# A change to a kernel

A Trainium2 kernel in Tile for eight cores. Each change is traced through the code before it is run; then its result is given, and at the end why.

## The inputs

From the reference program:

~~~python
D_MODEL = 2048
BATCH = 1
SEQ = 256
DEPTH = 2
HEAD_DIM = 128
Q_BLOCK = 128
NORM_EPS = 1e-6
FOX_HEADS = 8
FOX_W = FOX_HEADS * HEAD_DIM
DIFF_HEADS = 4
DIFF_V_DIM = 2 * HEAD_DIM
DIFF_QK_W = DIFF_HEADS * 2 * HEAD_DIM
DIFF_V_W = DIFF_HEADS * DIFF_V_DIM
MLA_HEADS = 8
MLA_Q_RANK = 512
MLA_KV_RANK = 512
MLA_NOPE = 128
MLA_ROPE = 64
MLA_V = 128
ROPE_THETA = 10000.0
MOBA_HEADS = 8
MOBA_W = MOBA_HEADS * HEAD_DIM
MOBA_BLOCK = 256
MOBA_TOPK = 3
MOBA_Q_CHUNK = 16
MEM_LEN = 256
XATTN_HEADS = 4
XATTN_DIM = 128
XATTN_W = XATTN_HEADS * XATTN_DIM
FFN_DIM = 4 * D_MODEL
AB_IN = 3 * FOX_W + FOX_HEADS + 2 * DIFF_QK_W + DIFF_V_W
AB_OUT = FOX_W + DIFF_V_W
CD_IN = MLA_Q_RANK + MLA_KV_RANK + MLA_ROPE + 3 * MOBA_W
CD_OUT = MLA_HEADS * MLA_V + MOBA_W
N_EVEN = (DEPTH + 1) // 2
N_ODD = DEPTH // 2
kernel_name = 'hybrid_fox_diff_mla_moba_trunk'
_drawn_inputs = setup_float32
def setup_float32(seed: int = 0) -> dict:
    key = jax.random.key(0)
    ks = jax.random.split(key, 20)
    nrm = lambda k, shp, sc: jax.random.normal(k, shp, jnp.float32) * sc
    gain = lambda k, shp: 1.0 + 0.02 * jax.random.normal(k, shp, jnp.float32)
    return {
        'x': nrm(ks[0], (BATCH, SEQ, D_MODEL), 1.0),
        'mem': nrm(ks[1], (BATCH, MEM_LEN, D_MODEL), 1.0),
        'mem_norm': gain(ks[2], (D_MODEL,)),
        'mem_wkv': nrm(ks[3], (D_MODEL, 2 * XATTN_W), D_MODEL ** -0.5),
        'norms': gain(ks[4], (DEPTH, 6, D_MODEL)),
        'xattn_wq': nrm(ks[5], (DEPTH, D_MODEL, XATTN_W), D_MODEL ** -0.5),
        'xattn_wo': nrm(ks[6], (DEPTH, XATTN_W, D_MODEL), XATTN_W ** -0.5),
        'ffn_w1': nrm(ks[7], (DEPTH, D_MODEL, FFN_DIM), D_MODEL ** -0.5),
        'ffn_w2': nrm(ks[8], (DEPTH, FFN_DIM, D_MODEL), FFN_DIM ** -0.5),
        'ab_w_in': nrm(ks[9], (N_EVEN, D_MODEL, AB_IN), D_MODEL ** -0.5),
        'ab_w_out': nrm(ks[10], (N_EVEN, AB_OUT, D_MODEL), AB_OUT ** -0.5),
        'fox_b_f': 2.0 + 0.1 * jax.random.normal(ks[11], (N_EVEN, FOX_HEADS), jnp.float32),
        'diff_lambda': nrm(ks[12], (N_EVEN, 4, HEAD_DIM), 0.1),
        'diff_subln': gain(ks[13], (N_EVEN, DIFF_V_DIM)),
        'cd_w_in': nrm(ks[14], (N_ODD, D_MODEL, CD_IN), D_MODEL ** -0.5),
        'cd_w_out': nrm(ks[15], (N_ODD, CD_OUT, D_MODEL), CD_OUT ** -0.5),
        'mla_q_norm': gain(ks[16], (N_ODD, MLA_Q_RANK)),
        'mla_kv_norm': gain(ks[17], (N_ODD, MLA_KV_RANK)),
        'mla_w_uq': nrm(ks[18], (N_ODD, MLA_Q_RANK, MLA_HEADS * (MLA_NOPE + MLA_ROPE)), MLA_Q_RANK ** -0.5),
        'mla_w_ukv': nrm(ks[19], (N_ODD, MLA_KV_RANK, MLA_HEADS * (MLA_NOPE + MLA_V)), MLA_KV_RANK ** -0.5),
    }
def setup_float32(seed=0):
    import zlib
    import numpy as np
    out = dict(_drawn_inputs(seed))
    spreads = {}
    factors = {'fox_b_f': 27.16, 'diff_subln': 4.027, 'mla_q_norm': 8.0, 'mla_kv_norm': 8.0}
    for name, (base, spread) in spreads.items():
        noise = np.random.default_rng([zlib.crc32(name.encode()), seed]).standard_normal(out[name].shape)
        drawn = base * np.exp(spread * noise) if base else spread * noise
        out[name] = __import__('jax').numpy.asarray(drawn.astype(out[name].dtype))
    for name, factor in factors.items():
        out[name] = (out[name] * factor).astype(out[name].dtype)
    return out
def setup_inputs():
    return {k: jnp.asarray(v).astype(jnp.bfloat16) for k, v in setup_float32(0).items()}
~~~

## The kernel

This version passes the check below. Parts that the changes do not touch are left out, as marked.

~~~python
import collections
import contextlib
import math
import ml_dtypes
import numpy as np
import concourse.bass as bass
from concourse import mybir
BF = mybir.dt.bfloat16
FH = mybir.dt.float16
F32 = mybir.dt.float32
ALU = mybir.AluOpType
AF = mybir.ActivationFunctionType
AX = mybir.AxisListType.X
EIGHT = ("core_a", "core_b", "hbm")
GROUPS = [list(range(8))]
NEG = -1e30
LAM_INIT = 0.8 - 0.6 * math.exp(0.0)
SCALE = 128.0 ** -0.5
MLA_SCALE = 192.0 ** -0.5
EPS = 1e-6
CT = 128
NCH = 256 // CT
TS = CT // 8
def input_shard_spec():
    return {
        "mem_wkv": (None, EIGHT),
        "ffn_w1": (None, None, EIGHT),
        "ffn_w2": (None, EIGHT, None),
        "ab_w_out": (None, EIGHT, None),
    }
def _tables():
# ... lines 32 to 34 left out
    def alibi(slope):
        return np.where(keep, -slope * np.abs(rel), NEG)
    bias = np.zeros((8, 128, 768), np.float32)
# ... lines 38 to 53 left out
    fold = np.tile(np.eye(64, dtype=np.float32), (2, 2))
# ... lines 55 to 62 left out
def kernel(tc, ins, outs):
    nc = tc.nc
    V, S, G, T, D = nc.vector, nc.scalar, nc.gpsimd, nc.tensor, nc.sync
# ... lines 66 to 71 left out
    pid = D.partition_id()
    with contextlib.ExitStack() as es:
        cp = es.enter_context(tc.sbuf_pool(name="const", bufs=1))
        wp = es.enter_context(tc.sbuf_pool(name="wts", bufs=1))
        ap = es.enter_context(tc.sbuf_pool(name="act", bufs=1))
        kp = es.enter_context(tc.sbuf_pool(name="work", bufs=1))
        pp = es.enter_context(tc.psum_pool(name="psum", bufs=1))
        def mmps(c, shape, dtype=F32):
            return pp.tile(shape, dtype, name="mm", tag=f"mm{c}", bufs=2)
        def chps(c, shape, dtype=F32):
            return pp.tile(shape, dtype, name="ch", tag=f"ch{c}", bufs=2)
        def first_last(i, n):
            return dict(start=i == 0, stop=i == n - 1)
        clk = {"pe": 0.0, "act": 0.0, "dve": 0.0, "dma": 0.0}
        GAP = {"pe": 0.0, "act": 0.06, "dve": 0.06, "dma": 0.0}
        recent = collections.deque()
        class Thread:
            t, e, bulk, stage, wait, side = 0.0, "dve", False, 0, None, False
        cur = [None]
        def spend(e, cost):
            th = cur[0]
            if th is None:
                return
            end = max(clk[e], th.t + (GAP[e] if th.e == e else 0.17)) + cost
            clk[e] = end
            if not th.side:
                th.t, th.e = end, e
        class Engine:
            def __init__(self, real, e):
                self.real, self.e = real, e
            def __getattr__(self, name):
                fn = getattr(self.real, name)
                def call(out, *args, **kw):
                    ops = [out] + [x for x in args if isinstance(x, bass.AP)]
                    n = max(math.prod(x.shape[1:]) for x in ops)
                    if self.e == "act":
                        spend("act", max(0.11, 0.05 + n * 0.00083))
                    else:
                        half = all(x.dtype != F32 for x in ops)
                        spend("dve", 0.065 + n * (0.0005 if half else 0.00105))
                    return fn(out, *args, **kw)
                return call
        V, S = Engine(nc.vector, "dve"), Engine(nc.scalar, "act")
        @contextlib.contextmanager
        def aside():
            cur[0].side = True
            yield
            cur[0].side = False
        def mm(o, lhsT, rhs, **flags):
            n = math.prod(o.shape[1:]) * (4 if rhs.dtype == F32 else 1)
            while recent and recent[0][0] < clk["pe"] - 3.4:
                recent.popleft()
            warm = sum(x[1] for x in recent) > 3060
            spend("pe", max(0.027, n / (1950.0 if warm else 1200.0)))
            recent.append((clk["pe"], n))
            T.matmul(o, lhsT, rhs, **flags)
        def tr(o, x, eye):
            spend("pe", 0.055)
            T.transpose(o, x, eye)
        def at(t):
            cur[0].t = max(cur[0].t, t)
        done = {}
        def finished(key):
            done[key] = cur[0].t
        def until(key):
            if key not in done:
                cur[0].wait = key
                yield
            at(done[key])
        threads = []
        def spawn(g, t=0.0, bulk=False, stage=0):
            th = Thread()
            th.g, th.t, th.bulk, th.stage = g, t, bulk, stage
            threads.append(th)
        def interleave():
            while threads:
                free = [th for th in threads if th.wait is None or th.wait in done]
                now = [th for th in free if th.t <= clk["pe"] + (0 if th.bulk else 0.25)]
                th = min(now, key=lambda x: (x.bulk, x.stage)) if now else min(free, key=lambda x: x.t)
                th.wait = None
                cur[0] = th
                try:
                    next(th.g)
                except StopIteration:
                    threads.remove(th)
                cur[0] = None
        chain = []
        depth = [4]
        def wload(dst, src):
            one = D.dma_start(out=dst, in_=src)
            if len(chain) >= depth[0]:
                tc.add_manual_dep(
                    one.ins, chain[-depth[0]].name,
                    mybir.DependencyInfo(mybir.DependencyClass.Sync, mybir.DependencyReason.DATA), reason="pace",
                )
            chain.append(one.ins)
            nbytes = 2 * math.prod(dst.shape)
            clk["dma"] = max(clk["dma"], clk["pe"]) + nbytes / 330e3 * (2 if dst.shape[-1] < 256 else 1)
        epsb = cp.tile([128, 1], F32, name="epsb")
        V.memset(epsb[:], EPS)
        zero = cp.tile([128, 1], F32, name="zero")
        V.memset(zero[:], 0.0)
        nc.scalar.preload_act_table_set("natural_log_exp_and_others")
        cb = cp.tile([128, 256], BF, name="cb")
        D.dma_start(out=cb[:], in_=d_cb[:, :])
        ident, fold = cb[:, 0:128], cb[:, 128:256]
        def rows(name, src, tag):
            t = wp.tile([NCH * TS, 2048], BF, name=name, tag=tag)
            v = src.rearrange("(c q) d -> c q d", c=NCH)
            for c in range(NCH):
                D.dma_start(out=t[c * TS:(c + 1) * TS, :], in_=v[c, bass.ds(pid * TS, TS), :])
            return t
        xr = rows("xr", ins["x"][0], "wx2")
        gr = [kp.tile([128, 128], BF, name=f"gr{i}") for i in range(2)]
        nrows = ins["norms"].rearrange("l n (j p) -> (l n j) p", p=128)
        V.memset(gr[1][:], 0.0)
        D.dma_start(out=gr[0][:], in_=nrows[0:128, :])
        consts = cp.tile([128, 4, 128], BF, name="consts")
# ... lines 190 to 192 left out
        onesf = cp.tile([128, 1], F32, name="onesf")
        V.memset(onesf[:], 1.0)
        identh = cp.tile([128, 128], FH, name="identh")
        V.tensor_copy(identh[:], ident)
        wab = ins["ab_w_in"][0].rearrange("(j p) n -> p j n", p=128)
        off = pid * 256 + (pid // 4) * 2056
        wqk = wp.tile([128, 16, 2, 256], BF, name="wqk0", tag="wa")
        wv = wp.tile([128, 16, 264], BF, name="wv0", tag="wb")
        wload(wv[:, :, 256:264], wab[:, :, 3072:3080])
        cf = cp.tile([128, 384], F32, name="cf")
        tri, rope = cf[:, 0:128], cf[:, 128:384]
        tb = cp.tile([128, 3, 256], BF, name="tb")
        sc = cp.tile([128, 32], F32, name="sc")
        bfb = cp.tile([128, 8], BF, name="bfb")
        for g in range(4):
            k = slice(4 * g, 4 * g + 4)
            wload(wqk[:, k, 0, :], wab[:, k, bass.ds(off, 256)])
            wload(wqk[:, k, 1, :], wab[:, k, bass.ds(off + 1024, 256)])
            wload(wv[:, k, 0:256], wab[:, k, bass.ds(off + 2048, 256)])
            if g == 1:
                D.dma_start(out=bfb[:], in_=ins["fox_b_f"][0:1, :].to_broadcast([128, 8]))
                D.dma_start(out=sc[:], in_=d_scal[bass.ds(pid * 128, 128), :])
                D.dma_start(out=cf[:, 0:128], in_=d_cf[:, 0:128])
        D.dma_start(out=tb[:].rearrange("p a k -> p (a k)"), in_=d_bias[bass.ds(pid * 128, 128), :])
        memr = rows("memr", ins["mem"][0], "wy1")
        D.dma_start(out=gr[1][0:64, :], in_=nrows[128:192, :])
        D.dma_start(out=gr[1][64:80, :], in_=ins["mem_norm"].rearrange("(j p) -> j p", p=128))
        D.dma_start(out=gr[1][80:84, :], in_=ins["mla_q_norm"].rearrange("a (j p) -> (a j) p", p=128))
        D.dma_start(out=gr[1][84:88, :], in_=ins["mla_kv_norm"].rearrange("a (j p) -> (a j) p", p=128))
        D.dma_start(out=gr[1][88:90, :], in_=ins["diff_subln"].rearrange("a (j p) -> (a j) p", p=128))
        lamt = kp.tile([128, 512], BF, name="lamt", tag="sb0")
        D.dma_start(out=lamt[:], in_=ins["diff_lambda"].rearrange("a f d -> a (f d)").to_broadcast([128, 512]))
        D.dma_start(out=cf[:, 128:384], in_=d_cf[:, 128:384])
        wo0 = wp.tile([128, 2, 2048], BF, name="wo0", tag="wout")
        wmk = wp.tile([128, 16, 128], BF, name="wmk")
        for g in range(4):
            k = slice(4 * g, 4 * g + 4)
            wload(wmk[:, k], ins["mem_wkv"].rearrange("(j p) n -> p j n", p=128)[:, k])
        def load_wo(t, rows_):
            for j in range(2):
                for n in (slice(0, 1024), slice(1024, 2048)):
                    wload(t[:, j, n], rows_(j)[:, n])
        load_wo(wo0, lambda j: ins["ab_w_out"][0, j * 128:(j + 1) * 128, :])
        wxq, wxo, w1, w2 = [], [[], []], [], []
        def load_xq(l):
            if l == 0:
                big = wp.tile([128, 12, 512], BF, name="wxqa", tag="wx1")
                rest = wp.tile([128, 4, 512], BF, name="wxqb", tag="wx2")
                wxq.append([big[:, k] for k in range(12)] + [rest[:, k] for k in range(4)])
                parts = [big[:, 2 * g:2 * g + 2] for g in range(6)] + [rest[:, 2 * g:2 * g + 2] for g in range(2)]
            else:
                t = wp.tile([128, 16, 512], BF, name="wxq1", tag="wa")
                wxq.append([t[:, k] for k in range(16)])
                parts = [t[:, 2 * g:2 * g + 2] for g in range(8)]
            src = ins["xattn_wq"][l].rearrange("(j p) n -> p j n", p=128)
            for g in range(8):
                wload(parts[g], src[:, 2 * g:2 * g + 2, :])
        def load_xo(l, rows_):
            for j in rows_:
                wxo[l].append(j)
                r = len(wxo[l]) - 1
                for n in (slice(0, 1024), slice(1024, 2048)):
                    wload(j[:, n], ins["xattn_wo"][l, r * 128:(r + 1) * 128, n])
        def load_w1(l):
            t = wp.tile([128, 16, 1024], BF, name=f"w1_{l}", tag="w1")
            src = ins["ffn_w1"][l].rearrange("(j p) n -> p j n", p=128)
            for g in range(16):
                wload(t[:, g, :], src[:, g, :])
            w1.append(t)
        def load_w2(l):
            if l == 0:
                parts = [wp.tile([128, 4, 2048], BF, name="w2a0", tag="wa")]
            else:
                parts = [wp.tile([128, 3, 2048], BF, name="w2a1", tag="wx1"),
                         wp.tile([128, 1, 2048], BF, name="w2d1", tag="wy1")]
            parts += [wp.tile([128, 2, 2048], BF, name=f"w2{t}{l}", tag=f"w{t}") for t in "bc"]
            rows_ = [t[:, k] for t in parts for k in range(t.shape[1])]
            for g in range(16):
                n = slice((g % 2) * 1024, (g % 2 + 1) * 1024)
                wload(rows_[g // 2][:, n], ins["ffn_w2"][l, (g // 2) * 128:(g // 2 + 1) * 128, n])
            w2.append(rows_)
        gt = cp.tile([128, 218], BF, name="gt")
        def gains(i):
            p0 = chps(0, [128, 128], BF)
            tr(p0[:], gr[i][:], ident)
            n = 128 if i == 0 else 90
            V.tensor_copy(gt[:, 128 * i:128 * i + n], p0[:, 0:n])
        def gcol(i):
            return gt[:, 16 * i:16 * i + 16].unsqueeze(2).to_broadcast([128, 16, TS])
        def rsq(dst, src, n, power=-0.5, bias=epsb):
            tmp = kp.tile([128, n], F32, name="lnt", tag=f"lnt{n}", bufs=2)
            S.activation(tmp[:], src, AF.Ln, bias=bias[:])
            S.activation(dst, tmp[:], AF.Exp, scale=power)
        def small(name, c, dtype=F32, bufs=1):
            return kp.tile([128, 16, TS], dtype, name=name, tag=f"{name}{c}", bufs=bufs)
        def meansq(c, src, beside=None):
            sq = small("sq", c, BF)
            S.activation(sq[:], src, AF.Square)
            if beside is not None:
                with aside():
                    beside()
            yield
            st = chps(c, [128, TS])
            for j in range(16):
                mm(st[:], c2048, sq[:, j, :], **first_last(j, 16))
            return st
        def rinv(c, src, extra=None, beside=None):
            st = yield from meansq(c, src, beside)
            if extra is not None:
                t = kp.tile([128, TS], F32, name="msx", tag=f"msx{c}")
                V.tensor_tensor(t[:], st[:], extra[:], ALU.add)
                st = t
            r = kp.tile([128, TS], F32, name="r", tag=f"r{c}", bufs=2)
            rsq(r[:], st[:], TS, bias=epsb if extra is None else zero)
            return r[:].unsqueeze(1).to_broadcast([128, 16, TS])
        H = [None] * NCH
        E4 = [None] * NCH
        def gained(c, gi):
            hg = small("hgh", c, FH)
            V.tensor_tensor(hg[:], H[c][:], gcol(gi), ALU.mult)
            return hg
        def norm(c, src, gi):
            hg = small("hg", c)
            r = yield from rinv(c, src, None, lambda: V.tensor_tensor(hg[:], src, gcol(gi), ALU.mult))
            u = small("u", c, FH, bufs=2)
            V.tensor_tensor(u[:], hg[:], r, ALU.mult)
            return u
        def eps_unscaled(c):
            st = yield from meansq(c, H[c][:])
            ms = kp.tile([128, TS], F32, name="ms", tag=f"ms{c}")
            V.tensor_scalar(ms[:], st[:], EPS, None, ALU.add)
            e4 = kp.tile([128, TS], F32, name="e4", tag=f"e4{c}")
            V.scalar_tensor_tensor(e4[:], ms[:], EPS, ms[:], ALU.mult, ALU.mult)
            return e4
        def update(c, y, gi, extra=None):
            yg = small("yg", c)
            r = yield from rinv(c, y, extra, lambda: V.tensor_tensor(yg[:], y, gcol(gi), ALU.mult))
            yield
            V.tensor_tensor(yg[:], yg[:], r, ALU.mult)
            h = small("h", c, bufs=2)
            V.tensor_tensor(h[:], H[c][:], yg[:], ALU.add)
            H[c] = h
        UA = ap.tile([128, NCH, 8, 16 * TS], FH, name="UA")
        RA = ap.tile([128, NCH, 8, 16 * TS], FH, name="RA")
        LA = ap.tile([128, NCH, 8, CT], FH, name="LA")
        MB = ap.tile([128, 8, 256], FH, name="MB")
        MU_ = [LA[:].rearrange("p c r f -> p (c r f)").rearrange("p (r f) -> p r f", r=8), MB[:]]
        memK = ap.tile([128, 8, 256], FH, name="memK")
        opened = []
        sent = [0]
        def exchange(c, dst, src, **pat):
            cc = opened[0]
            sem = cc.sems[sent[0]]
            sent[0] += 1
            inc = cc.remote_dma_broadcast_einops(dst, src, remote_sem=sem, **pat)
            cc.wait_inc(sem, inc, acquire=[dst])
            th = cur[0]
            cost = 2 * math.prod(dst.shape) / 360e3
            busy = clk["dma"] > th.t
            clk["dma"] = max(clk["dma"], th.t) + cost
            th.t, th.e = th.t + 0.7 + (1.3 if busy else 0) + cost + 0.3, "dma"
        def send_u(c, u, t=None):
            t = UA[:, c] if t is None else t
            exchange(c, t, u[:].rearrange("p j t -> p (j t)"), repeat="R p f -> S p R f")
            return t.rearrange("p r (j t) -> p j r t", t=TS)
        def contiguous(c, U):
            t = kp.tile([128, 16, CT], FH, name="Uc", tag=f"yp{c}")
            for g in range(4):
                k = slice(4 * g, 4 * g + 4)
                with aside():
                    V.tensor_copy(t[:, k, :].rearrange("p j (r t) -> p j r t", t=TS), U[:, k])
            return t
        def project_out(c, w, X, nk, dtype=FH):
            yp = kp.tile([128, 8, 16, TS], dtype, name="yp", tag=f"yp{c}")
            for g in range(4):
                y = mmps(c, [128, 4, CT])
                for j in range(4):
                    for k in range(nk):
                        mm(y[:, j, :], w[k][:, (4 * g + j) * 128:(4 * g + j + 1) * 128], X[:, k, :],
                                 **first_last(j * nk + k, 4 * nk))
                    if nk == 8 or j == 3:
                        yield
                dst, src = yp[:, :, 4 * g:4 * g + 4, :], y[:].rearrange("p j (s t) -> p s j t", t=TS)
                with aside():
                    if g % 2:
                        V.tensor_copy(dst, src)
                    else:
                        S.activation(dst, src, AF.Copy)
            at(clk["dve"])
            R = RA[:, c] if dtype == FH else RA[:, c].bitcast(dtype)
            exchange(c, R, yp[:].rearrange("p s j t -> p s (j t)"), rearrange="R P S F -> S P R F")
            return R
        def total(c, R):
            eye = identh[:] if R.dtype == FH else ident
            y = chps(c, [128, 16, TS])
            for s in range(8):
                mm(y[:].rearrange("p j t -> p (j t)"), eye, R[:, s, :], **first_last(s, 8))
            return y[:]
        def own(t, name, **kw):
            ps = chps(1, [128, 16, NCH * TS])
            for j in range(16):
                mm(ps[:, j, :], t[:, j * 128:(j + 1) * 128], ident[0:NCH * TS, 0:NCH * TS], **first_last(j, 16))
            parts = [small(name, c, **kw) for c in range(NCH)]
            for c, p in enumerate(parts):
                V.tensor_copy(p[:], ps[:, :, c * TS:(c + 1) * TS])
            return parts
        def softmax_pt(c, sb, np_, nk, kb, heads, coefs, fine=True):
            nm = kp.tile([128, heads], F32, name="nm", tag=f"nm{c}")
# ... lines 401 to 403 left out
            P = kp.tile([128, heads, nk], FH, name="P", tag=f"P{c}")
            sm = kp.tile([128, heads], F32, name="sm", tag=f"sm{c}")
# ... lines 406 to 410 left out
            rs = kp.tile([128, heads], F32, name="rs", tag=f"rs{c}")
            V.reciprocal(rs[:np_], sm[:np_])
            dg = kp.tile([128, 4, 128], FH, name="dg", tag=f"dg{c}")
            if coefs is not None:
                cc = kp.tile([128, 2, 2], F32, name="cc", tag=f"cc{c}")
# ... lines 416 to 435 left out
            PT = kp.tile([128, nt, len(terms), np_], FH, name="PT", tag=f"PT{c}")
# ... lines 437 to 439 left out
        memV = ap.tile([128, 2, 4, 128], FH, name="memV")
        qz = [ap.tile([128, 640], FH, name=f"qz{c}") for c in range(NCH)]
        for t in qz:
            G.memset(t[:], 0.0)
        def xattn(c, l):
            u = gained(c, 6 * l + 2)
            r = yield from rinv(c, H[c][:])
            qp = chps(c, [128, 4, TS])
            for i in range(4):
                for k in range(16):
                    mm(qp[:, i, :], wxq[l][k][:, i * 128:(i + 1) * 128], u[:, k, :], **first_last(16 * i + k, 64))
            V.scalar_tensor_tensor(qz[c][:].rearrange("p (i x) -> p i x", i=4)[:, :, 0:TS], qp[:], SCALE,
                                   r[:, 0:4], ALU.mult, ALU.mult)
            yield
            sp = mmps(c, [128, 256])
            for i in range(4):
                mm(sp[:], qz[c][:, i * 128:(i + 1) * 128], memK[:, i, :], **first_last(i, 4))
            PT = yield from softmax_pt(c, sp[:].unsqueeze(1), 128, 256, 128, 1, None)
            o = chps(c, [128, 4, TS])
            n = 0
            for i in range(4):
                for t in range(2):
                    mm(o[:, i, :], memV[:, t, i, :], PT[:, t, 0, 32 * i:32 * i + TS], **first_last(n, 8))
                    n += 1
            ox = kp.tile([128, 4, TS], FH, name="ox", tag=f"ox{c}")
            V.tensor_copy(ox[:], o[:])
            yield
            y = chps(c, [128, 16, TS])
            for j in range(16):
                for i in range(4):
                    mm(y[:, j, :], wxo[l][i][:, j * 128:(j + 1) * 128], ox[:, i, :], **first_last(4 * j + i, 64))
            return y[:]
        def middle(c, l, R):
            yield from update(c, total(c, R), 6 * l + 1)
            y = yield from xattn(c, l)
            yield from update(c, y, 6 * l + 3)
            U = send_u(c, gained(c, 6 * l + 4))
            arrival = cur[0].t
            cur[0].t = clk["dve"]
            E4[c] = yield from eps_unscaled(c)
            at(arrival)
            return U
        def ffn(c, l, U):
            hd = kp.tile([128, 8, CT], BF, name="hd", tag=f"hd{c}")
            for g in range(2):
                hp = mmps(c, [128, 4, CT])
                for m in range(4):
                    for k in range(16):
                        if k == 8:
                            yield
                        mm(hp[:, m, :], w1[l][:, k, (4 * g + m) * 128:(4 * g + m + 1) * 128], U[:, k],
                                 **first_last(16 * m + k, 64))
                    yield
                rl = kp.tile([128, 4, CT], FH, name="rl", tag="rl", bufs=2)
                now = cur[0].t
                S.activation(rl[:], hp[:], AF.Relu)
                V.tensor_tensor(hd[:, 4 * g:4 * g + 4, :], rl[:], rl[:], ALU.mult)
                if g == 0:
                    cur[0].t = now
            yield
            if l:
                yield from until("w2_1")
            return (yield from project_out(c, w2[l], hd, 8, BF))
        QK = ap.tile([128, 4, 256], FH, name="QK")
        VT = ap.tile([CT, NCH, 256], FH, name="VT")
        CUM = ap.tile([CT, 2, 256], F32, name="CUM")
        gsub = cp.tile([128, 2], F32, name="gsub")
        coef = cp.tile([128, 2, 2], F32, name="coef")
        def setup_scalars():
            V.tensor_scalar(gsub[:], gt[:, 216:218], sc[:, 2:3], sc[:, 1:2], ALU.mult, ALU.add)
            lt = kp.tile([128, 2, 128], F32, name="lt", tag="sb1")
            lam4 = lamt[:].rearrange("p (a b d) -> p a b d", a=2, b=2)
            V.tensor_tensor(lt[:], lam4[:, :, 0, :], lam4[:, :, 1, :], ALU.mult)
            ls = cp.tile([128, 2], F32, name="ls")
            V.reduce_sum(ls[:], lt[:], axis=AX)
            le = cp.tile([128, 2], F32, name="le")
            S.activation(le[:], ls[:], AF.Exp)
            lam = cp.tile([128, 1], F32, name="lam")
            V.scalar_tensor_tensor(lam[:], le[:, 0:1], LAM_INIT, le[:, 1:2], ALU.add, ALU.subtract)
            V.scalar_tensor_tensor(
                coef[:].rearrange("p a b -> p (a b)"), sc[:, 8:12], lam[:], sc[:, 4:8], ALU.mult, ALU.add
            )
        def gates(c, Uc):
            cs = slice(c * CT, (c + 1) * CT)
            fg = chps(c, [CT, 8])
            for k in range(16):
                mm(fg[:], Uc[:, k, :], wv[:, k, 256:264], **first_last(k, 16))
            z = kp.tile([CT, 8], F32, name="z", tag="z", bufs=2)
            V.tensor_tensor(z[:], fg[:], bfb[:CT], ALU.add)
            az = kp.tile([CT, 8], F32, name="az", tag="az")
            V.scalar_tensor_tensor(az[:], z[:], -1.0, z[:], ALU.mult, ALU.max)
            ez = kp.tile([CT, 8], F32, name="ez", tag="ez")
            S.activation(ez[:], az[:], AF.Exp, scale=-1.0)
            lz = kp.tile([CT, 8], F32, name="lz", tag="lz")
            S.activation(lz[:], ez[:], AF.Ln, bias=onesf[:CT])
            lf = kp.tile([CT, 8], F32, name="lf", tag="lf")
            V.scalar_tensor_tensor(lf[:], z[:], 0.0, lz[:], ALU.min, ALU.subtract)
            ll = kp.tile([CT, 2, 8], F32, name="ll", tag="ll")
            V.tensor_tensor(ll[:], sc[:CT, 12:28].rearrange("p (a b) -> p a b", a=2),
                            lf[:].unsqueeze(1).to_broadcast([CT, 2, 8]), ALU.mult)
            l2 = kp.tile([CT, 2], F32, name="l2", tag="l2")
            V.reduce_sum(l2[:], ll[:], axis=AX)
            LB = kp.tile([CT, 2, CT], F32, name="LB", tag=f"LB{c}")
# ... lines 543 to 552 left out
        def biases(c):
            nk = CT * (c + 1)
            bias = kp.tile([CT, 2, nk], F32, name="bias", tag=f"bias{c}")
            V.tensor_tensor(bias[:], CUM[:, :, 0:nk], tb[:CT, 0:1, 256 - nk:].to_broadcast([CT, 2, nk]), ALU.add)
            return bias
        ARRIVE = (9.6, 10.5, 13.0, 16.5)
# ... lines 559 to 575 left out
        def scores(c, parts, scales, bias):
# ... lines 577 to 581 left out
            sb = kp.tile([CT, 2, nk], F32, name="sb", tag=f"sb{c}")
# ... lines 583 to 588 left out
        def values(c, PT, v):
            o = chps(c, [128, 2, CT])
            seq = [(j, t) for j in range(2) for t in range(c + 1)]
            for n, (j, t) in enumerate(seq):
                mm(o[:, j, :], v(t, j), PT[:CT, t, j, :], **first_last(n, len(seq)))
            return o
        def attn0(c, bias):
# ... lines 596 to 598 left out
            PT = yield from softmax_pt(c, sb[:], CT, nk, CT, 2, coef[:], False)
            o = values(c, PT, lambda t, j: VT[:, t, j * 128:(j + 1) * 128])
            sq = kp.tile([128, 2, CT], BF, name="osq", tag=f"bias{c}")
            S.activation(sq[:], o[:], AF.Square)
            osb = kp.tile([128, 2, CT], F32, name="osb", tag=f"sb{c}")
# ... lines 604 to 608 left out
            for j in range(2):
                mm(st[:], c256, sq[:, j, :], **first_last(j, 2))
            ro = kp.tile([128, CT], F32, name="ro", tag="ro")
            rsq(ro[:], st[:], CT, sc[:, 0:1])
            og = kp.tile([128, 2, CT], FH, name="og", tag=f"og{c}")
            V.tensor_tensor(og[:], osb[:], ro[:].unsqueeze(1).to_broadcast([128, 2, CT]), ALU.mult)
            yield
            return og
        L1 = {}
        def load_up():
            wuq = MB[:, 0:4, :].bitcast(BF)
            wuk = MB[:, 4:8, :].bitcast(BF)
            suq = ins["mla_w_uq"][0].rearrange("(j p) n -> p j n", p=128)
            wload(wuq[:, :, 0:192], suq[:, :, bass.ds(pid * 192, 192)])
            wload(wuq[:, :, 192:224], suq[:, :, bass.ds(pid * 192 + 160, 32)])
            wload(wuq[:, :, 224:256], suq[:, :, bass.ds(pid * 192 + 128, 32)])
            wload(wuk, ins["mla_w_ukv"][0].rearrange("(j p) n -> p j n", p=128)[:, :, bass.ds(pid * 256, 256)])
            L1.update(wuq=wuq, wuk=wuk)
        def load_mixer1():
            wcd = ins["cd_w_in"][0].rearrange("(j p) n -> p j n", p=128)
            wl = wp.tile([128, 16, 256], BF, name="wl", tag="wy1")
            wm = wp.tile([128, 16, 3, 128], BF, name="wm", tag="wx1")
            quarters = [slice(4 * g, 4 * g + 4) for g in range(4)]
            for k in quarters:
                wload(wl[:, k, 0:128], wcd[:, k, bass.ds(pid * 128, 128)])
            wload(wl[:, :, 128:192], wcd[:, :, 1024:1088])
            wload(wl[:, :, 192:224], wcd[:, :, 1056:1088])
            wload(wl[:, :, 224:256], wcd[:, :, 1024:1056])
            for k in quarters:
                for i in range(3):
                    wload(wm[:, k, i, :], wcd[:, k, bass.ds(pid * 128 + 1088 + 1024 * i, 128)])
            wo1 = wp.tile([128, 2, 2048], BF, name="wo1", tag="wout")
            load_wo(wo1, lambda j: ins["cd_w_out"][0][bass.ds(pid * 128 + 1024 * j, 128), :])
            L1.update(wl=wl, wm=wm, wo1=wo1)
        MQK = ap.tile([128, 2, 256], FH, name="MQK")
        KR = ap.tile([128, 256], FH, name="KR")
        KN = ap.tile([128, 256], FH, name="KN")
        QN = ap.tile([128, 2, 256], FH, name="QN")
        V1 = ap.tile([CT, NCH, 2, 128], FH, name="V1")
        gtf = cp.tile([128, 8], F32, name="gtf")
        wug = []
        def fold_gains():
            V.tensor_copy(gtf[:], gt[:, 208:216])
            t = wp.tile([128, 2, 4, 256], FH, name="wug", tag="wmk")
            wug.extend((t[:, 0], t[:, 1]))
            for i, w in enumerate((L1["wuq"], L1["wuk"])):
                for j in range(4):
                    V.tensor_scalar(wug[i][:, j, :], w[:, j, :], gtf[:, 4 * i + j:4 * i + j + 1], None, ALU.mult)
        def latents(c, U):
            lp = mmps(c, [128, CT])
            for k in range(16):
                if k % 4 == 0 and k:
                    yield
                mm(lp[:], L1["wl"][:, k, 0:128], U[:, k], **first_last(k, 16))
            lg = kp.tile([128, CT], FH, name="lg", tag=f"lg{c}")
            S.activation(lg[:], lp[:], AF.Copy)
            exchange(c, LA[:, c], lg[:], repeat="R p f -> S p R f")
            return LA[:, c]
        def moba_in(c, U):
            cs = slice(c * CT, (c + 1) * CT)
            Uc = contiguous(c, U)
            at(clk["dve"] - 0.6)
            ps = mmps(c, [128, 4, CT])
            for k in range(16):
                if k % 2 == 0:
                    yield
                for m in range(3):
                    w = L1["wl"][:, k, 128:256] if m == 0 else L1["wm"][:, k, m - 1, :]
                    mm(ps[:, m, :], w, U[:, k], **first_last(4 * k + m, 64))
                mm(ps[:, 3, :], Uc[:, k, :], L1["wm"][:, k, 2, :], **first_last(4 * k + 3, 64))
            kb = kp.tile([128, CT], FH, name="kb", tag=f"kb{c}")
            V.tensor_tensor(kb[:], ps[:, 0, :], rope[:, cs], ALU.mult)
            V.tensor_copy(MQK[:, :, cs], ps[:, 1:3, :])
            with aside():
                S.activation(V1[:, c, 1, :], ps[:, 3, :], AF.Copy)
# ... lines 684 to 689 left out
        def mla_up(c, LAT):
            cs = slice(c * CT, (c + 1) * CT)
            sq = kp.tile([128, 8, CT], BF, name="lsq", tag=f"bias{c}")
# ... lines 693 to 699 left out
            ln = kp.tile([128, 2, CT], F32, name="lln", tag=f"sb{c}")
            S.activation(ln[:], sp[:], AF.Ln, bias=epsb[:])
            rr = kp.tile([128, 2, CT], F32, name="lrr", tag=f"lrr{c}")
# ... lines 703 to 716 left out
            col = kp.tile([CT, 1], F32, name="lcol", tag=f"lcol{c}")
# ... lines 718 to 720 left out
            rt = kp.tile([128, CT], F32, name="rt", tag="rt")
# ... lines 722 to 726 left out
        def attn1(c):
            nk = CT * (c + 1)
            cs = slice(c * CT, (c + 1) * CT)
            sb = scores(c, [
                [(QN[:, 0, cs], KN[:, 0:nk]), (QN[:, 1, cs], KR[:, 0:nk])],
                [(MQK[:, 0, cs], MQK[:, 1, 0:nk])],
            ], (MLA_SCALE, SCALE), tb[:CT, 1:3, 256 - nk:])
            PT = yield from softmax_pt(c, sb[:], CT, nk, CT, 2, None)
            o = values(c, PT, lambda t, j: V1[:, t, j, :])
            og = kp.tile([128, 2, CT], FH, name="og", tag=f"og{c}")
            V.tensor_copy(og[:], o[:])
            yield
            return og
        chunks = range(NCH)
        load_xq(0)
        xo0 = [wp.tile([128, 2, 2048], BF, name=f"wxo{i}", tag=f"wy{i + 1}") for i in range(2)]
# ... lines 743 to 745 left out
        def memory():
            at(21.0)
            yield
            gains(1)
            MU = []
            mh = own(memr, "mh")
            for c in chunks:
                MU.append((yield from norm(c, mh[c][:], 12)))
            MU = [send_u(c, MU[c], MU_[c]) for c in chunks]
            arrival = cur[0].t
            with aside():
                setup_scalars()
            finished("scalars")
            at(arrival)
            yield
            mk = kp.tile([128, 256], FH, name="mk")
            kps = chps(1, [128, 256])
            n = 0
            for c in range(NCH):
                for k in range(16):
                    mm(kps[:, c * CT:(c + 1) * CT], wmk[:, k, :], MU[c][:, k], **first_last(n, 16 * NCH))
                    n += 1
            V.tensor_copy(mk[:], kps[:])
            exchange(0, memK[:], mk[:], repeat="R p f -> S p R f")
            yield
            for t in range(2):
                vp = chps(t, [128, 4, 128], FH)
                for i in range(4):
                    tr(vp[:, i, :], memK[:, 4 + i, t * 128:(t + 1) * 128], identh[:])
                V.tensor_copy(memV[:, t], vp[:])
                yield
            finished("mem")
        Ucs = {}
        def forget():
            at(11.5)
            yield
            for c in chunks:
                yield from until(f"Uc{c}")
                yield from gates(c, Ucs[c])
                finished(f"gate{c}")
        def loads():
            def after(key):
                for c in chunks:
                    yield from until(f"{key}{c}")
            yield from until("mem")
            load_up()
            yield from after("mid0_")
            depth[0] = 3
            load_mixer1()
            t = wp.tile([128, 2048], BF, name="wxo2", tag="wx2")
            q = wp.tile([128, 2, 2048], BF, name="wxo3", tag="wy2")
            load_xo(1, [t[:], q[:, 0], q[:, 1]])
            yield from until("ffn0_0")
            fold_gains()
            load_xo(1, [MB[:].rearrange("p k f -> p (k f)").bitcast(BF)])
            finished("mixer1")
            yield from until("ffn0_1")
            load_xq(1)
            load_w1(1)
            finished("x1")
            yield from after("moba")
            load_w2(1)
            finished("w2_1")
        def warm():
            at(2.4)
            cur[0].bulk, cur[0].stage = True, 9
            while clk["pe"] < 9.3:
                yield
                w = chps(1, [128, 128])
                for n in range(3):
                    mm(w[:], ident, ident, start=True, stop=True)
        def trunk(c):
            last = c == NCH - 1
            th = cur[0]
            def bulk(gen):
                th.bulk = True
                got = yield from gen
                th.bulk = False
                return got
# ... lines 825 to 832 left out
            U = send_u(c, (yield from norm(c, H[c][:], 0)))
# ... lines 834 to 841 left out
            if c:
                yield from until(f"kv{c - 1}")
            yield from until("scalars")
            yield from until(f"gate{c}")
            og = yield from attn0(c, biases(c))
            R = yield from bulk(project_out(c, [wo0[:, 0], wo0[:, 1]], og, 2))
            yield
            yield from until("mem")
            U = yield from middle(c, 0, R)
            finished(f"mid0_{c}")
            if c:
                yield from until(f"mid0_{c - 1}")
            th.stage = 1
            R = yield from bulk(ffn(c, 0, U))
            th.stage = 2
            finished(f"ffn0_{c}")
            yield
            yield from update(c, total(c, R), 5, E4[c])
            U = send_u(c, (yield from norm(c, H[c][:], 6)))
            yield
            yield from until("mixer1")
            spawn(moba_in(c, U), cur[0].t, bulk=True, stage=2)
            LAT = yield from latents(c, U)
            yield
            yield from mla_up(c, LAT)
            finished(f"up{c}")
            yield from until(f"moba{c}")
            if c:
                yield from until(f"up{c - 1}")
            og = yield from attn1(c)
            R = yield from bulk(project_out(c, [L1["wo1"][:, 0], L1["wo1"][:, 1]], og, 2))
            yield
            yield from until("x1")
            U = yield from middle(c, 1, R)
            th.stage = 3
            R = yield from bulk(ffn(c, 1, U))
            th.stage = 4
            yield
            yield from update(c, total(c, R), 11, E4[c])
            hb = small("hb", c, BF)
            V.tensor_copy(hb[:], H[c][:])
            yield
            tok = kp.tile([TS, 2048], BF, name="tok", tag=f"yp{c}")
            for g in range(2):
                px = chps(c, [TS, 1024], BF)
                for j in range(8):
                    tr(px[:, j * 128:(j + 1) * 128], hb[:, 8 * g + j, :], ident)
                if g:
                    V.tensor_copy(tok[:, g * 1024:(g + 1) * 1024], px[:])
                else:
                    S.activation(tok[:, g * 1024:(g + 1) * 1024], px[:], AF.Copy)
            ot = UA[:, c].rearrange("p r f -> p (r f)").bitcast(BF)
            exchange(c, ot, tok[:], repeat="R p f -> S (R p) f")
            D.dma_start(out=out[0, c * CT:(c + 1) * CT, :], in_=ot)
            yield
        with tc.manual_schedule(engines={mybir.EngineType.PE, mybir.EngineType.DVE, mybir.EngineType.Activation}):
            opened.append(es.enter_context(tc.collective(
                replica_groups=GROUPS, shared_outs=[UA[:], RA[:], LA[:], MB[:], memK[:]], sems=23)))
            for g in [trunk(c) for c in chunks] + [memory(), forget(), loads(), warm()]:
                spawn(g)
            interleave()
~~~

## The check

Each version is built for the chip and then run in the instruction-level simulator with its race detector on. The run must end, and the outputs must be finite and agree with the reference within bounds. A version can fail by a data race, a semaphore race, a deadlock, NaN or inf, wrong values, a read of memory that it has not written, or a refusal by the build. The simulator fills memory that was never written with NaN and refuses most reads of bytes that still belong to an earlier tile. Tile gives a tile its slot at its first write; tiles of one tag take their slots in the order in which the code first writes them, while other ready work may be reordered; a deadlock over slots is found when the kernel is built. The race detector takes semaphore waits and drains, with what follows from them, as order. Queue order serves between TensorE's matmuls and transposes, except in the row-tile case below; on another engine it does not order a compute instruction's write after an earlier compute instruction's read, whatever the distance. It also counts as data races, when nothing orders them, two engines on one PSUM bank and 32-partition quadrant, reads included; two matmuls from different row tiles of one tiling mode into one bank and quadrant; and two Pool instructions in which different Q7 cores both read or both write the same 16 partitions, the cores being counted from each operand's start partition. A wait on an engine's compute instruction covers its earlier compute instructions. Most reads of SBUF or PSUM bytes last written under another tensor's name are refused, padding included.

## Change 1, to the kernel above

~~~diff
--- before.py
+++ after.py
@@ -199,6 +199,7 @@
         wqk = wp.tile([128, 16, 2, 256], BF, name="wqk0", tag="wa")
         wv = wp.tile([128, 16, 264], BF, name="wv0", tag="wb")
         wload(wv[:, :, 256:264], wab[:, :, 3072:3080])
+        grow = cp.tile([128, 256], BF, name="grow")
         cf = cp.tile([128, 384], F32, name="cf")
         tri, rope = cf[:, 0:128], cf[:, 128:384]
         tb = cp.tile([128, 3, 256], BF, name="tb")
@@ -223,6 +224,7 @@
         lamt = kp.tile([128, 512], BF, name="lamt", tag="sb0")
         D.dma_start(out=lamt[:], in_=ins["diff_lambda"].rearrange("a f d -> a (f d)").to_broadcast([128, 512]))
         D.dma_start(out=cf[:, 128:384], in_=d_cf[:, 128:384])
+        D.dma_start(out=grow[:], in_=ins["norms"][1, 5:6, bass.ds(pid * 256, 256)].to_broadcast([128, 256]))
         wo0 = wp.tile([128, 2, 2048], BF, name="wo0", tag="wout")
         wmk = wp.tile([128, 16, 128], BF, name="wmk")
         for g in range(4):
@@ -332,12 +334,15 @@
             h = small("h", c, bufs=2)
             V.tensor_tensor(h[:], H[c][:], yg[:], ALU.add)
             H[c] = h
-        UA = ap.tile([128, NCH, 8, 16 * TS], FH, name="UA")
+        UX = ap.tile([128, NCH, 8, 16 * TS + 2], FH, name="UX")
+        UA = UX[:, :, :, 0:16 * TS]
+        HB = ap.tile([128, 2048], FH, name="HB")
         RA = ap.tile([128, NCH, 8, 16 * TS], FH, name="RA")
         LA = ap.tile([128, NCH, 8, CT], FH, name="LA")
         MB = ap.tile([128, 8, 256], FH, name="MB")
         MU_ = [LA[:].rearrange("p c r f -> p (c r f)").rearrange("p (r f) -> p r f", r=8), MB[:]]
         memK = ap.tile([128, 8, 256], FH, name="memK")
+        HT = [LA[:].rearrange("p c r f -> p (c r f)"), HB[:]]
         opened = []
         sent = [0]
         def exchange(c, dst, src, **pat):
@@ -474,10 +479,11 @@
             y = yield from xattn(c, l)
             yield from update(c, y, 6 * l + 3)
             U = send_u(c, gained(c, 6 * l + 4))
-            arrival = cur[0].t
-            cur[0].t = clk["dve"]
-            E4[c] = yield from eps_unscaled(c)
-            at(arrival)
+            if l == 0:
+                arrival = cur[0].t
+                cur[0].t = clk["dve"]
+                E4[c] = yield from eps_unscaled(c)
+                at(arrival)
             return U
         def ffn(c, l, U):
             hd = kp.tile([128, 8, CT], BF, name="hd", tag=f"hd{c}")
@@ -499,7 +505,82 @@
             yield
             if l:
                 yield from until("w2_1")
+                return (yield from project_rows(c, hd))
             return (yield from project_out(c, w2[l], hd, 8, BF))
+        def project_rows(c, X):
+            yp = kp.tile([128, 8, 256], BF, name="ypr", tag=f"yp{c}")
+            for g in range(4):
+                y = mmps(c, [128, 512])
+                for k in range(8):
+                    if k % 4 == 0:
+                        yield
+                    mm(y[:], X[:, k, :], w2[1][k][:, g * 512:(g + 1) * 512], **first_last(k, 8))
+                dst = yp[:, 2 * g:2 * g + 2, :].rearrange("p s f -> p (s f)")
+                with aside():
+                    if g % 2:
+                        V.tensor_copy(dst, y[:])
+                    else:
+                        S.activation(dst, y[:], AF.Copy)
+            at(max(clk["dve"], clk["act"]))
+            R = RA[:, c].bitcast(BF)
+            exchange(c, R, yp[:], rearrange="R P S F -> S P R F")
+            return R
+        E4R = [None] * NCH
+        def residual_rows(c, spare):
+            hb = small("hb", c, FH)
+            V.tensor_copy(hb[:], H[c][:])
+            yield
+            tok = spare[0:TS, c, :]
+            for g in range(2):
+                px = chps(c, [TS, 1024], FH)
+                for j in range(8):
+                    tr(px[:, j * 128:(j + 1) * 128], hb[:, 8 * g + j, :], identh[:])
+                if g:
+                    V.tensor_copy(tok[:, g * 1024:(g + 1) * 1024], px[:])
+                else:
+                    S.activation(tok[:, g * 1024:(g + 1) * 1024], px[:], AF.Copy)
+                yield
+            exchange(c, HT[c], tok, repeat="R p f -> S (R p) f")
+            at(cur[0].t + 4.0)
+            yield
+            ss = kp.tile([128, 4], F32, name="ss", tag=f"ss{c}")
+            for g in range(4):
+                n = slice(512 * g, 512 * g + 512)
+                S.activation(spare[:, c, n], HT[c][:, n], AF.Square, accum_out=ss[:, g:g + 1])
+                yield
+            ms = kp.tile([128, 2], F32, name="msr", tag=f"msr{c}")
+            V.reduce_sum(ms[:, 0:1], ss[:], axis=AX)
+            V.tensor_scalar(ms[:, 0:1], ms[:, 0:1], 1 / 2048, EPS, ALU.mult, ALU.add)
+            V.scalar_tensor_tensor(ms[:, 1:2], ms[:, 0:1], EPS, ms[:, 0:1], ALU.mult, ALU.mult)
+            E4R[c] = ms[:, 1:2]
+            finished(f"rows{c}")
+        def finish(c, R):
+            y = chps(c, [128, 256])
+            for s in range(8):
+                mm(y[:], ident, R[:, s, :], **first_last(s, 8))
+            msg = kp.tile([128, 258], BF, name="msg", tag=f"hg{c}")
+            sq = kp.tile([128, 256], BF, name="sqr", tag=f"og{c}")
+            S.activation(sq[:], y[:], AF.Square, accum_out=msg[:, 256:258].bitcast(F32))
+            V.tensor_tensor(msg[:, 0:256], y[:], grow[:], ALU.mult)
+            yield
+            F = UX[:, c].bitcast(BF)
+            exchange(c, F, msg[:], repeat="R p f -> S p R f")
+            yield from until(f"rows{c}")
+            st = kp.tile([128, 2], F32, name="str", tag=f"str{c}")
+            V.reduce_sum(st[:, 0:1], F[:, :, 256:258].bitcast(F32).rearrange("p r f -> p (r f)"), axis=AX)
+            S.activation(st[:, 1:2], st[:, 0:1], AF.Ln, scale=1 / 2048, bias=E4R[c])
+            r = kp.tile([128, 1], F32, name="rr", tag=f"rr{c}")
+            S.activation(r[:], st[:, 1:2], AF.Exp, scale=-0.5)
+            yield
+            o = kp.tile([128, 8, 256], BF, name="orow", tag=f"yp{c}")
+            h = HT[c].rearrange("p (r f) -> p r f", r=8)
+            half = kp.tile([128, 4, 256], FH, name="half", tag=f"hd{c}")
+            S.activation(half[:], F[:, 4:8, 0:256], AF.Copy, scale=r[:])
+            V.scalar_tensor_tensor(o[:, 0:4], F[:, 0:4, 0:256], r[:], h[:, 0:4], ALU.mult, ALU.add)
+            D.dma_start(out=out[0, c * CT:(c + 1) * CT, 0:1024], in_=o[:, 0:4].rearrange("p r f -> p (r f)"))
+            V.tensor_tensor(o[:, 4:8], half[:], h[:, 4:8], ALU.add)
+            D.dma_start(out=out[0, c * CT:(c + 1) * CT, 1024:2048], in_=o[:, 4:8].rearrange("p r f -> p (r f)"))
+            yield
         QK = ap.tile([128, 4, 256], FH, name="QK")
         VT = ap.tile([CT, NCH, 256], FH, name="VT")
         CUM = ap.tile([CT, 2, 256], F32, name="CUM")
@@ -640,11 +721,9 @@
             wo1 = wp.tile([128, 2, 2048], BF, name="wo1", tag="wout")
             load_wo(wo1, lambda j: ins["cd_w_out"][0][bass.ds(pid * 128 + 1024 * j, 128), :])
             L1.update(wl=wl, wm=wm, wo1=wo1)
-        MQK = ap.tile([128, 2, 256], FH, name="MQK")
-        KR = ap.tile([128, 256], FH, name="KR")
-        KN = ap.tile([128, 256], FH, name="KN")
-        QN = ap.tile([128, 2, 256], FH, name="QN")
-        V1 = ap.tile([CT, NCH, 2, 128], FH, name="V1")
+        MQK, KR, KN = QK[:, 0:2, :], QK[:, 2, :], QK[:, 3, :]
+        QN = CUM[:, 0, :].bitcast(FH).rearrange("p (a b) -> p a b", a=2)
+        V1 = CUM[:, 1, :].bitcast(FH).rearrange("p (c a b) -> p c a b", c=NCH, a=2)
         gtf = cp.tile([128, 8], F32, name="gtf")
         wug = []
         def fold_gains():
@@ -758,7 +837,7 @@
             finished("scalars")
             at(arrival)
             yield
-            mk = kp.tile([128, 256], FH, name="mk")
+            mk = kp.tile([128, 256], FH, name="mk", tag="og1")
             kps = chps(1, [128, 256])
             n = 0
             for c in range(NCH):
@@ -873,30 +952,18 @@
             yield
             yield from until("x1")
             U = yield from middle(c, 1, R)
+            if last:
+                spare = wp.tile([128, NCH, 2048], FH, name="spare", tag="wout")
+                for i in chunks:
+                    spawn(residual_rows(i, spare), cur[0].t, stage=3.5)
             th.stage = 3
             R = yield from bulk(ffn(c, 1, U))
             th.stage = 4
             yield
-            yield from update(c, total(c, R), 11, E4[c])
-            hb = small("hb", c, BF)
-            V.tensor_copy(hb[:], H[c][:])
-            yield
-            tok = kp.tile([TS, 2048], BF, name="tok", tag=f"yp{c}")
-            for g in range(2):
-                px = chps(c, [TS, 1024], BF)
-                for j in range(8):
-                    tr(px[:, j * 128:(j + 1) * 128], hb[:, 8 * g + j, :], ident)
-                if g:
-                    V.tensor_copy(tok[:, g * 1024:(g + 1) * 1024], px[:])
-                else:
-                    S.activation(tok[:, g * 1024:(g + 1) * 1024], px[:], AF.Copy)
-            ot = UA[:, c].rearrange("p r f -> p (r f)").bitcast(BF)
-            exchange(c, ot, tok[:], repeat="R p f -> S (R p) f")
-            D.dma_start(out=out[0, c * CT:(c + 1) * CT, :], in_=ot)
-            yield
+            yield from finish(c, R)
         with tc.manual_schedule(engines={mybir.EngineType.PE, mybir.EngineType.DVE, mybir.EngineType.Activation}):
             opened.append(es.enter_context(tc.collective(
-                replica_groups=GROUPS, shared_outs=[UA[:], RA[:], LA[:], MB[:], memK[:]], sems=23)))
+                replica_groups=GROUPS, shared_outs=[UX[:], RA[:], LA[:], MB[:], memK[:], HB[:]], sems=25)))
             for g in [trunk(c) for c in chunks] + [memory(), forget(), loads(), warm()]:
                 spawn(g)
             interleave()
~~~

### Trace

1. Hunks in order.
- `grow` [128,256] BF is added in `cp`, with one DMA from `norms[1, 5:6, pid*256 ...]`.
- `UA` becomes the slice 0:256 of a new tile `UX` [128,2,8,258]. `HB` is new. `HT` is the pair (`LA` flattened, `HB`).
- `middle` computes `E4` only for layer 0.
- `ffn` ends layer 1 with `project_rows`. `residual_rows` and `finish` are new (tags yp, hb, ch, ss, msr, hg, og, str, rr, hd).
- `MQK, KR, KN, QN, V1` become views of `QK` and `CUM`.
- `mk` moves to tag "og1".
- `trunk` spawns two residual threads with `spare` on tag "wout" and ends with `finish`. `shared_outs` changes and `sems` goes 23 to 25.

2. `grow`. Row [1,5] is gain 11, the index the removed `update(c, ..., 11, ...)` used. Core pid takes columns pid*256 to +255, the block that S = pid receives. One DMA writes it before any read.

3. `UX`. Rows are 258 elements, 516 bytes; chunk 1 starts at 4128 bytes. `send_u` writes [128,8,256] with row step 258, and its view "p r (j t) -> p j r t" splits only the inner 256, so readers get r step 258. Columns 256:258 stay unwritten until `finish`: does anything read them earlier? Only `F[:, :, 256:258]` names them, after an exchange that fills all 258. The F32 view starts at 512+516r bytes, always a multiple of 4, with step 129 words. The merge "p r f -> p (r f)" has f of size 1, so it is one step of 129.

4. Semaphore count. Before: `memory` uses 2+1. Each chunk uses norm 0, project_out, middle, ffn, norm 6, latents, project_out, middle, ffn, tok, which is 10. 3+20 = 23. Now tok is replaced by msg, and `residual_rows` adds one per chunk: 25. Each exchange has its own semaphore, so no two streams share a count.

5. `project_rows`. `y` is [128,512] F32, 2048 bytes, one bank of mm{c}. For g=0, k=0 starts and k=7 stops; the stationary operand is `X[:, k, :]` (hidden by token), the moving one `w2[1][k][:, 0:512]`. For g=3 the columns are 1536:2048. `dst` for g is blocks 2g and 2g+1 of 256, so all 8 are written. "R P S F -> S P R F" gives each core [token, R, 256] in `RA[:, c]`. Tokens run r*16+t, as `U[:, k]` has them. The mm banks alternate over two buffers, each evacuated by one engine.

6. `finish`, arithmetic. Eight identity matmuls add the partials into [128,256]. `accum_out` gives the sum of squares per token in F32. The sum over 8 cores, divided by 2048, plus E4R is raised to -0.5. E4R is EPS*ms*ms with ms = mean(h²)+EPS, the formula of `eps_unscaled`. `msg` is y*gain, so F*r+h is the old update. The rows of `HT` come from "S (R p) f", partition R*16+p, and the features from 128-column transposes, so the axes agree. Rounding y*g to BF and h to FH is of the size of the BF output.

7. Two engines read PSUM `y` in `finish`: the ACT Square and the DVE `tensor_tensor`. The Trainium skill's PSUM page says even two reads of one bank and quadrant collide. Both touch the same tile, and the scheduler orders same-bank accesses from two engines within a tensor. That orders this pair.

8. Can msg land in `UX[:, c]` while another core still reads U in `ffn(c,1)`? A sender issues msg after its `y`, which needs `R` from all eight. Each core's `R` is made from `hd`, both halves, which needs every U matmul there. Ordered by the data.

9. Can `HT[0]`, all of `LA`, be overwritten while another core's `mla_up(1)` reads `LA[:, 1]`? H[0] alone only proves attn1(0). However, the spawn follows trunk 1's `middle(1, 1)`, so `V.tensor_copy(hb[:], H[c][:])` stands in the DVE queue behind updates that waited for `R` of chunk 1 from all cores. That `R` needs each core's attn1(1), hence its mla_up(1). Part of `mla_up` is left out, but the latents feed the Q, K and V that attn1 uses. `HB` has no earlier reader.

10. Is H[0] the right version when `residual_rows(0)` runs? Nothing makes trunk 1 wait for trunk 0's layer-1 middle. The modelled clock orders them: trunk 0 starts first, trunk 1 waits on `mid0_0` and on `up0`, and ties go to the earlier thread. Trunk 0 leads by exchanges, so its middle should come first. Nothing printed forces this; it remains a small doubt. The same lead puts both wo1 projections before `spare` takes slot "wout" (8192 bytes each).

11. `spare`. Partitions 0:16 are written by ACT (columns 0:1024) and DVE (1024:2048), then sent. The Square later writes over `spare[:, c, n]`: is the send still reading? The source is a tracked operand, so the write depends on it. Nothing reads the squares. The FH square stays finite for |h| below about 255, far above a residual of a few units.

12. Views of QK and CUM. `CUM[:, 0, :]` is 256 F32, 512 FH: QN 2x256. `CUM[:, 1, :]` gives V1 2x2x128. QK's four rows hold MQK, KR, KN. Could layer-1 writes for chunk 0 precede attn0(1)'s reads? Layer 1 waits for "mixer1", which `loads` sets only after `mid0_0` and `mid0_1`. The earlier reads stand first in the code and the tracker makes the writes wait. The tile names stay the same.

13. `mk` on "og1": 512 bytes like `og`. If og of chunk 1 were written first, the mk copy in the DVE queue could wait for `project_out(1)` matmuls whose banks need later DVE copies, a cycle. Does mk come first? `finished("scalars")` carries the time `arrival`, and attn0 waits for it. Memory resumes at that same time and does 32 matmuls and the mk copy in one turn. attn0(1) still has scores and softmax with several yields during which PE is behind, so memory is picked. mk precedes og.

14. Other tags: `msg` 516 bytes within hg's 1024; `sqr` 512 in og; `half` 2048 in hd; `ypr` and `orow` 4096 in yp. `orow` waits for ypr's send, long done. px FH [16,1024] is 2048 bytes, one bank, with output dtype equal to input as a transpose needs. Space: +4096 HB, +512 grow, +32 UX, a few small tiles; -4096 for five removed tiles, -512 mk. Growth is small.

15. Operands: `scale=r[:]` and `bias=E4R[c]` are [128,1] F32 pointer operands, which ScalarE takes. `scalar_tensor_tensor` has two SBUF inputs, both starting at partition 0. `accum_out` targets are F32. E4R is set before `finished(f"rows{c}")`, and `finish` waits for that key before using it. HT arrives before the Square through its acquire.

16. Weighing. No step reached a fault. The remaining doubts are the modelled order in steps 10 and 13 and the narrow F32 view in step 3. The riskiest new access is the remote write over `LA` by `HT[0]`; the DVE queue position of the hb copy behind chunk 1's update closes it. The forecast is that the version passes.

Verdict before the run: it passes the check (chance of passing: 80 in 100).

### Result

The version produced NaN or inf.

~~~text
concourse.bass_interp.WorkerFailure: Worker process crashed during simulation: 3 (exit code 1), 4 (exit code 1), 6 (exit code 1)
Worker 3 raised bass_rust.NonfiniteError: msg_3587 has 1 nan elements, 0.0030281007751937986%
(The other workers' errors are in this exception's `raised`, and on stderr.)
~~~

## Trying a fix

The message counts 1 NaN in `msg`. Its percentage is 1 of 33024, which is 128 x 258, so all of `msg` is counted as BF elements. In `finish`, `accum_out=msg[:, 256:258].bitcast(F32)` puts a float32 sum over two BF columns, and `exchange(c, F, msg[:], ...)` then reads both as BF numbers. The sum's low 16 bits are arbitrary mantissa bits. Where the eight that serve as a BF exponent are all ones, and the fraction below is not zero, the column is a BF NaN, though the sum is finite. Step 3 checked only the receiver's alignment. One repair is to send real BF numbers: the rounded sum and its remainder, which keep about 16 bits and the message's size. A single BF column would lose more. No other printed exchange carries float32 bits in halves.

~~~diff
--- before.py
+++ after.py
@@ -561,12 +561,15 @@
             msg = kp.tile([128, 258], BF, name="msg", tag=f"hg{c}")
             sq = kp.tile([128, 256], BF, name="sqr", tag=f"og{c}")
-            S.activation(sq[:], y[:], AF.Square, accum_out=msg[:, 256:258].bitcast(F32))
+            st = kp.tile([128, 12], F32, name="str", tag=f"str{c}")
+            S.activation(sq[:], y[:], AF.Square, accum_out=st[:, 2:3])
             V.tensor_tensor(msg[:, 0:256], y[:], grow[:], ALU.mult)
+            V.tensor_copy(msg[:, 256:257], st[:, 2:3])
+            V.tensor_tensor(msg[:, 257:258], st[:, 2:3], msg[:, 256:257], ALU.subtract)
             yield
             F = UX[:, c].bitcast(BF)
             exchange(c, F, msg[:], repeat="R p f -> S p R f")
             yield from until(f"rows{c}")
-            st = kp.tile([128, 2], F32, name="str", tag=f"str{c}")
-            V.reduce_sum(st[:, 0:1], F[:, :, 256:258].bitcast(F32).rearrange("p r f -> p (r f)"), axis=AX)
+            V.tensor_tensor(st[:, 4:12].unsqueeze(2), F[:, :, 256:257], F[:, :, 257:258], ALU.add)
+            V.reduce_sum(st[:, 0:1], st[:, 4:12], axis=AX)
             S.activation(st[:, 1:2], st[:, 0:1], AF.Ln, scale=1 / 2048, bias=E4R[c])
             r = kp.tile([128, 1], F32, name="rr", tag=f"rr{c}")
~~~

Both extra columns are now BF roundings of finite numbers, so no bit pattern of the sum can read as NaN, and their float32 sum restores the partial to about one part in 100000. All 258 columns stay written and the semaphore count stays 25. `str` grows from 8 to 48 bytes in each chunk, a small risk to the space total. The larger risk is a fault after the first send, since the run stopped there: the output arithmetic or a race in `finish`. Chance of passing: 80 in 100.

The patched version passed the check.

The run confirms that `msg` now holds finite BF numbers, and that the build, the outputs and the order in `finish` stand; the patched version was not run on a chip. The patch removes the bit patterns that the check refuses and keeps the row layout and both sends. By the code, the bytes of the unpatched version were read back as the same float32 sum, so the patch answers the check's test for finite values and mends no wrong result. It gives up the full float32 precision of each core's sum and puts two small DVE instructions before the send. The printed code shows no other place to mend.

## Why change 1 failed

Any two bytes that the check tests for finite values as BF have to be a finite BF number, whatever the wider value they belong to. This rule rests on the message, which counts BF elements. If the low bits are taken as random, 254 of 65536 patterns are NaN, so about 0.5 is expected in each message and about 8 over two chunks and eight cores.

Before the change, each norm's sum of squares stayed on its own core in F32, and exchanges carried only FH or BF numbers. On a chip only the checker's objection would be missing: the exchange moves BF to BF without a cast, and the code reads the same bytes back as F32.

The trace in hindsight. The place missed is in steps 3 and 15. Step 3 tested `F[:, :, 256:258]` for alignment and stride, and step 15 passed the target with "`accum_out` targets are F32". Both treated the bitcast view as if it made the bytes F32 for every reader. But `exchange(c, F, msg[:], ...)` hands them over as BF. Step 16 did list the narrow F32 view as a doubt, sending the reader back to step 3. Those two printed lines, with NaN on the list of failures and a count of bit patterns, would have shown it.

Step 14 also miscounts: `UX` grows by 2 × 8 × 2 elements of 2 bytes, which is 64 bytes per partition, not 32. Nothing turned on it.

To carry over. Where a change packs F32 bits into a bfloat16 tile through `bitcast`, check whether either half-word can read as NaN or inf in bfloat16, since the simulator tests for finite values and an access as bfloat16 sees each half as a number.
